# A change to a kernel

A Trainium2 kernel in Tile for eight cores. Each change is traced through the code before it is run; then its result is given, and at the end why.

## The inputs

From the reference program:

~~~python
D_MODEL = 2048
BATCH = 1
SEQ = 256
DEPTH = 2
CHUNK = 64
N_META = 16
D_FF = 4 * D_MODEL
MIX_WIDTH = D_MODEL
POOL_WIDTH = MIX_WIDTH // 2
POOL_WINDOWS = (2, 4, 8, 16)
POOL_GROUP = POOL_WIDTH // len(POOL_WINDOWS)
SSM_WIDTH = MIX_WIDTH - POOL_WIDTH
SSM_GROUP_CH = 16
SSM_GROUPS = SSM_WIDTH // SSM_GROUP_CH
SSM_STATE = 64
DT_MIN = 0.001
DT_MAX = 0.1
HEAD_DIM = 128
N_HEADS = D_MODEL // HEAD_DIM
N_KV_HEADS = 4
KV_GROUP = N_HEADS // N_KV_HEADS
IDX_HEADS = 16
IDX_DIM = 64
ROPE_THETA = 500000.0
ROPE_FRAC = 4
TOPK_MAX = 256
Q_BLOCK = 128
EPS = 1e-6
N_EVEN = (DEPTH + 1) // 2
N_ODD = DEPTH // 2
Q_W = N_HEADS * HEAD_DIM
KV_W = N_KV_HEADS * HEAD_DIM
IQ_W = IDX_HEADS * IDX_DIM
C_IN_WIDTH = Q_W + 2 * KV_W + IQ_W + IDX_DIM + IDX_HEADS
kernel_name = 'hybrid_pool_s5_dsa_block'
_drawn_inputs = setup_float32
def setup_float32(seed: int = 0) -> dict:
    key = jax.random.key(0)
    ks = jax.random.split(key, 24)
    f32 = jnp.float32
    def nrm(k, shape, s):
        return jax.random.normal(k, shape, f32) * s
    n_idx = jnp.arange(SSM_STATE, dtype=f32)
    return {
        'x': nrm(ks[0], (BATCH, SEQ, D_MODEL), 1.0),
        'meta': nrm(ks[1], (N_META, D_MODEL), 1.0),
        'norm_g': 1.0 + nrm(ks[2], (DEPTH, 4, D_MODEL), 0.02),
        'ab_w_in': nrm(ks[3], (N_EVEN, D_MODEL, MIX_WIDTH), D_MODEL ** -0.5),
        'pool_w': nrm(ks[4], (N_EVEN, len(POOL_WINDOWS), POOL_GROUP, POOL_GROUP), POOL_GROUP ** -0.5),
        'pool_scale': 1.0 + nrm(ks[5], (N_EVEN, POOL_WIDTH), 0.02),
        's5_lambda_re': -0.5 + nrm(ks[6], (N_EVEN, SSM_GROUPS, SSM_STATE), 0.01),
        's5_lambda_im': math.pi * n_idx + nrm(ks[7], (N_EVEN, SSM_GROUPS, SSM_STATE), 0.01),
        's5_log_dt': jax.random.uniform(ks[8], (N_EVEN, SSM_GROUPS), f32, math.log(DT_MIN), math.log(DT_MAX)),
        's5_b_re': nrm(ks[9], (N_EVEN, SSM_GROUPS, SSM_STATE, SSM_GROUP_CH), (2.0 * SSM_GROUP_CH) ** -0.5),
        's5_b_im': nrm(ks[10], (N_EVEN, SSM_GROUPS, SSM_STATE, SSM_GROUP_CH), (2.0 * SSM_GROUP_CH) ** -0.5),
        's5_c_re': nrm(ks[11], (N_EVEN, SSM_GROUPS, SSM_GROUP_CH, SSM_STATE), (2.0 * SSM_STATE) ** -0.5),
        's5_c_im': nrm(ks[12], (N_EVEN, SSM_GROUPS, SSM_GROUP_CH, SSM_STATE), (2.0 * SSM_STATE) ** -0.5),
        's5_d': nrm(ks[13], (N_EVEN, SSM_GROUPS, SSM_GROUP_CH), 1.0),
        's5_w_glu': nrm(ks[14], (N_EVEN, SSM_WIDTH, SSM_WIDTH), SSM_WIDTH ** -0.5),
        'ab_w_out': nrm(ks[15], (N_EVEN, MIX_WIDTH, D_MODEL), MIX_WIDTH ** -0.5),
        'c_w_in': nrm(ks[16], (N_ODD, D_MODEL, C_IN_WIDTH), D_MODEL ** -0.5),
        'c_w_out': nrm(ks[17], (N_ODD, Q_W, D_MODEL), Q_W ** -0.5),
        'mlp_w1': nrm(ks[18], (DEPTH, D_MODEL, D_FF), D_MODEL ** -0.5),
        'mlp_w2': nrm(ks[19], (DEPTH, D_FF, D_MODEL), D_FF ** -0.5),
    }
def setup_float32(seed=0):
    import zlib
    import numpy as np
    out = dict(_drawn_inputs(seed))
    spreads = {}
    factors = {}
    for name, (base, spread) in spreads.items():
        noise = np.random.default_rng([zlib.crc32(name.encode()), seed]).standard_normal(out[name].shape)
        drawn = base * np.exp(spread * noise) if base else spread * noise
        out[name] = __import__('jax').numpy.asarray(drawn.astype(out[name].dtype))
    for name, factor in factors.items():
        out[name] = (out[name] * factor).astype(out[name].dtype)
    return out
def setup_inputs():
    return {k: jnp.asarray(v).astype(jnp.bfloat16) for k, v in setup_float32(0).items()}
~~~

## The kernel

This version passes the check below. Parts that the changes do not touch are left out, as marked.

~~~python
import math
import numpy as np
import ml_dtypes
from concourse import mybir
import concourse.bass as bass
AF = mybir.ActivationFunctionType
OP = mybir.AluOpType
AX = mybir.AxisListType
bf = mybir.dt.bfloat16
hf = mybir.dt.float16
f32 = mybir.dt.float32
ALL = ("core_a", "core_b", "hbm")
G8 = [list(range(8))]
NB = ml_dtypes.bfloat16
T, TX, NM, KT = 272, 256, 16, 16
EPS = 1e-6
NC = 68
L = 4
def input_shard_spec():
    return {
        "x": (None, ALL, None),
        "meta": (ALL, None),
# ... lines 23 to 37 left out
def exch_pos():
    pos = []
    for h in range(2):
        for r in range(8):
            pos.append(2 * r + h)
            pos += [16 + 32 * r + 16 * h + j for j in range(16)]
    return np.array(pos)
def constants():
    pos = exch_pos()
    ident = np.eye(128, dtype=np.float32)
    p128 = np.zeros((128, 128), np.float32)
    for m in range(16):
# ... lines 50 to 57 left out
    for d in (128, 64):
# ... lines 59 to 66 left out
        tabs += [np.tile(c, (128 // d, 1)), np.tile(s, (128 // d, 1))]
    cb = np.concatenate([ident, p128, p64], axis=1).astype(NB)
    ct = np.concatenate(tabs, axis=1).astype(np.float16)
    idx = np.concatenate([np.arange(L + 1), L * np.arange(NC)]).astype(np.float32)
    cf = np.tile(idx[None, :], (128, 1)).astype(np.float32)
# ... lines 72 to 90 left out
    for h in range(2):
        for p in range(128):
            sl[p, h, 16 * h + p % 16] = 1
    return cb, ct, cf, pg.reshape(512, 3 * T).astype(np.float16), al.reshape(256, T), sl.reshape(128, 64)
def kernel(tc, ins, outs):
    from contextlib import ExitStack
    with ExitStack() as st:
        _kernel(tc, ins, outs, st)
def _kernel(tc, ins, outs, st):
    nc = tc.nc
    V, S, P, PE, SP = nc.vector, nc.scalar, nc.gpsimd, nc.tensor, nc.sync
# ... lines 102 to 107 left out
    def ps(dt=f32):
        cnt[0] += 1
        return pp.tile([128, 512 if dt == f32 else 1024], dt, name=f"ps{cnt[0]}", tag="ps")
    early = tc.sbuf_pool(name="early", bufs=1)
    cur = [early.__enter__()]
    def sb(shape, dt, name, tag=None):
        return cur[0].tile(shape, dt, name=name, tag=tag or name)
    def keep(shape, dt, name):
        return pool.tile(shape, dt, name=name)
    def mm(out, l, r, start, stop, **k):
        PE.matmul(out, l, r, start=start, stop=stop, **k)
    fz = pool.tile([128, 512], hf, name="fz")
    fbank = fp.tile([128, 512], f32, name="fbank")
    def fill(n):
        for _ in range(n):
            PE.matmul(fbank[:], fz[:, 0:128], fz[:], start=True, stop=True)
    tog = [0]
    def evac(out, in_):
        tog[0] += 1
        if tog[0] % 2:
            V.tensor_copy(out, in_)
        else:
            S.copy(out, in_)
    cb_n, ct_n, cf_n, pg_n, al_n, sl_n = constants()
    cb_d = nc.inline_tensor(cb_n, name="k_cb")
    ct_d = nc.inline_tensor(ct_n, name="k_ct")
    cf_d = nc.inline_tensor(cf_n, name="k_cf")
    pg_d = nc.inline_tensor(pg_n, name="k_pg")
    al_d = nc.inline_tensor(al_n, name="k_al")
    sl_d = nc.inline_tensor(sl_n, name="k_sl")
    pid = SP.partition_id()
    cb = keep([128, cb_n.shape[1]], bf, "cb")
    ctb = keep([128, 4 * T], hf, "ctb")
    w1t = keep([128, KT, 1024], bf, "w1t")
    w2t = keep([128, 8, 2048], bf, "w2t")
    xown = w2t[0:34, 3, :]
    ws = w2t[:, 4, :].rearrange("p (k c) -> p k c", k=KT)
    wp = w2t[:, 5:7, :].rearrange("p a b -> p (a b)").rearrange("p (k c) -> p k c", k=KT)
    wg = w2t[:, 7, 0:1024].rearrange("p (k c) -> p k c", k=8)
    pw = w2t[:, 7, 1024:1280].rearrange("p (k c) -> p k c", k=2)
    cf = sb([128, L + 1 + NC], f32, "cf")
    ngraw = keep([128, 128], bf, "ngraw")
    lamraw = sb([8, 128], bf, "lamraw")
    ldt = sb([128, 4], bf, "ldt")
    braw = sb([128, 2, 4, 16], bf, "braw")
    craw = sb([128, 2, 2, 64], bf, "craw")
    S.dma_start(out=xown[0:32, :], in_=ins["x"][0])
    S.dma_start(out=xown[32:34, :], in_=ins["meta"][:, :])
    S.dma_start(out=cb[:, 0:128], in_=cb_d[:, 0:128])
    S.dma_start(out=cf[:], in_=cf_d[:, :])
    ldv = ins["s5_log_dt"].rearrange("o (j e) -> o e j", e=2)
    for e in range(2):
        P.dma_start(out=ldt[64 * e : 64 * e + 64, :], in_=ldv[:, e, :].to_broadcast([64, 4]))
    for ri, b in enumerate(("s5_b_re", "s5_b_im")):
        P.dma_start(out=braw[:, ri, :, :], in_=ins[b][0].rearrange("(j e) n c -> (e n) j c", e=2))
    SP.dma_start(out=lamraw[0:4, :], in_=ins["s5_lambda_re"].rearrange("o (j e) n -> (o j) (e n)", e=2))
    SP.dma_start(out=lamraw[4:8, :], in_=ins["s5_lambda_im"].rearrange("o (j e) n -> (o j) (e n)", e=2))
    SP.dma_start(out=ngraw[:], in_=ins["norm_g"].rearrange("l i (k p) -> (l i k) p", p=128))
    wiv = ins["ab_w_in"][0].rearrange("(k p) c -> p k c", p=128)
    for ks in (slice(0, 8), slice(8, 16)):
        SP.dma_start(out=ws[:, ks, :], in_=wiv[:, ks, bass.ds(pid * 128 + 1024, 128)])
        if ks.start == 0:
            for ri, c in enumerate(("s5_c_re", "s5_c_im")):
                SP.dma_start(out=craw[:, ri, 0, :], in_=ins[c][0].rearrange("g c n -> (g c) n"))
    dcol = sb([128, 1], bf, "dcol")
    SP.dma_start(out=dcol[:], in_=ins["s5_d"].rearrange("o g c -> (g c) o"))
    pscol = sb([128, 1], bf, "pscol")
    SP.dma_start(out=pscol[:], in_=ins["pool_scale"].rearrange("o c -> c o"))
    pgt = sb([128, 3, T], hf, "pgt")
    wo = keep([128, 2, 2048], bf, "wo")
    gate_t = keep([1, 128], hf, "gate_t")
    ngate = [0]
    def gate(ap):
        i = ngate[0]
        ngate[0] += 1
        w = 2 if ap.dtype == f32 else 1
        o = gate_t[0:1, 2 * i : 2 * i + w]
        SP.dma_start(out=o.bitcast(ap.dtype) if ap.dtype != hf else o, in_=ap)
    loads = []
    def pump(ap, n=1):
        if loads:
            gate(ap)
        for _ in range(n):
            if loads:
                loads.pop(0)()
    def add(out, in_):
        loads.append(lambda: SP.dma_start(out=out, in_=in_))
    def load_w1(l):
        v = ins["mlp_w1"][l].rearrange("(k p) c -> p k c", p=128)
        for q in range(8):
            add(w1t[:, 2 * q : 2 * q + 2, :], v[:, 2 * q : 2 * q + 2, :])
    def load_w2(l):
        v = ins["mlp_w2"][l].rearrange("(k p) c -> p k c", p=128)
        for q in range(8):
            add(w2t[:, q, :], v[:, q, :])
    ident = cb[:, 0:128]
    p128 = cb[:, 128:256]
    p64 = cb[:, 256:384]
# ... lines 206 to 209 left out
    rsb2 = keep([128, 2, 8, KT * 17], hf, "rsb2")
    rsb = [rsb2[:, h] for h in range(2)]
    agb2 = keep([128, 8, 2, KT * 17], hf, "agb2")
    agb = [agb2[:, :, h, :] for h in range(2)]
    rsc = [rsb2[:, h, :, 0 : KT * 16] for h in range(2)]
    rbuf2 = keep([128, 8, 2, 17], f32, "rbuf2")
    rbuf = [rbuf2[:, :, h, :] for h in range(2)]
    scb = keep([128, 2, T], f32, "scb")
    mbuf = keep([128, 2, T], bf, "mbuf")
    obuf = [agb2[:].bitcast(bf).rearrange("p a h b -> p (a h b)")[:, 2048 * h : 2048 * h + 2048] for h in range(2)]
    shared = [t[:] for t in [ybuf, rsb2, scb, mbuf, agb2, rbuf2]]
    cc = st.enter_context(tc.collective(replica_groups=G8, shared_outs=shared, sems=44))
    sem = iter(cc.sems)
    def a2a(out, in_, pat="R p S f -> S p R f", later=None):
        s = next(sem)
        inc = cc.remote_dma_broadcast_einops(out, in_, remote_sem=s, rearrange=pat)
        if later is None:
            cc.wait_inc(s, inc, acquire=[out])
        else:
            later.append((s, inc, out))
    def gather(out, in_, pat="R p f -> S p R f"):
        s = next(sem)
        inc = cc.remote_dma_broadcast_einops(out, in_, remote_sem=s, repeat=pat)
        cc.wait_inc(s, inc, acquire=[out])
# ... lines 234 to 241 left out
    V.memset(mean1[:], 1.0 / 2048)
    wexp = sb([128, 2, L, 4, 2, 16], hf, "wexp")
    V.memset(wexp[:], 0.0)
    kl = sb([128, L, 128], hf, "kl")
    V.memset(kl[:], 0.0)
    caexp = sb([128, 2, L + 1, 4, 2, 16], hf, "caexp")
    P.memset(caexp[:], 0.0)
    identh = keep([128, 128], hf, "identh")
    ident32 = keep([32, 32], f32, "ident32")
    V.tensor_copy(identh[:], ident)
    V.tensor_copy(ident32[:], ident[0:32, 0:32])
    ops_ = ps(bf)
    for k in range(KT):
        PE.transpose(ops_[:, k * 34 : k * 34 + 34], xown[:, k * 128 : k * 128 + 128], ident[0:34, 0:34])
    lps = ps(bf)
    PE.transpose(lps[:, 0:8], lamraw[:], ident[0:8, 0:8])
    gps = ps(bf)
    PE.transpose(gps[:, 0:128], ngraw[:], ident)
    fill(4)
    lam = sb([128, 2, 4], f32, "lam")
# ... lines 262 to 265 left out
    V.tensor_tensor(
        marg[:],
        dl[:, 0, :].unsqueeze(2).to_broadcast([128, 4, L + 1]),
        cf[:, 0 : L + 1].unsqueeze(1).to_broadcast([128, 4, L + 1]),
        op=OP.mult,
    )
# ... lines 272 to 275 left out
    MAGIC = 1.5 * 2**23
    def turns(eng, lo, n, tag):
        a_ = sb([128, 2, 4, n], f32, f"ang{tag}")
        eng.tensor_tensor(
            a_[:, 1],
            dlp[:].unsqueeze(2).to_broadcast([128, 4, n]),
            cf[:, lo : lo + n].unsqueeze(1).to_broadcast([128, 4, n]),
            op=OP.mult,
        )
        eng.tensor_scalar(a_[:, 0], a_[:, 1], 0.25, None, op0=OP.add)
        yield a_
        r_ = sb([128, 2, 4, n], f32, f"rnd{tag}")
        eng.tensor_scalar(r_[:], a_[:], MAGIC, MAGIC, op0=OP.add, op1=OP.subtract)
        eng.tensor_tensor(a_[:], a_[:], r_[:], op=OP.subtract)
        yield a_
# ... lines 291 to 305 left out
    for h in range(2):
        V.tensor_tensor(
            xs[:, h, :, 1:17], xx[:, h], g0[:, 0].unsqueeze(2).to_broadcast([128, KT, 16]), op=OP.mult
        )
        gather(agb[h], xs[:, h].rearrange("p k j -> p (k j)"))
    sqx = sb([128, 2, KT, 17], bf, "sqx")
    S.activation(sqx[:, :, :, 1:17], xx, AF.Square)
    S.activation(sqx[:, :, :, 0], xm, AF.Square)
    S.copy(craw[:, :, 1, :], craw[:, :, 0, :])
    angb = next(big)
    xms = ps()
    for k in range(KT):
        mm(xms[:, 0:34], mean1[:], sqx[:, :, k, :], k == 0, k == KT - 1)
    xr = sb([128, 2, 17], f32, "xr")
    S.activation(xr[:].rearrange("p h j -> p (h j)"), xms[:, 0:34], AF.Sqrt, bias=epsc[:])
    cps = ps(bf)
    for ri in range(2):
        PE.transpose(cps[:, ri * 128 : ri * 128 + 128], craw[:, ri].rearrange("p d n -> p (d n)"), ident)
    tcnt = [0]
    def tt(a, b, op, shape=(128, 4), eng=None, dt_=f32):
        tcnt[0] += 1
        o = sb(list(shape), dt_, f"tt{tcnt[0]}")
        (eng or V).tensor_tensor(o[:], a, b, op=op)
        return o
    sq2 = tt(lam[:], lam[:], OP.mult, (128, 2, 4))
    den = tt(sq2[:, 0], sq2[:, 1], OP.add)
    V.reciprocal(den[:], den[:])
    lamd = tt(lam[:], den[:].unsqueeze(1).to_broadcast([128, 2, 4]), OP.mult, (128, 2, 4))
    pw2 = sb([128, 2, 4, L + 1], f32, "pw2")
    V.tensor_tensor(pw2[:], mag[:].unsqueeze(1).to_broadcast([128, 2, 4, L + 1]), trig[:], op=OP.mult)
    pw_re, pw_im = pw2[:, 0], pw2[:, 1]
    z2 = sb([128, 2, 4], f32, "z2")
    V.tensor_scalar(z2[:, 0], pw2[:, 0, :, 1], 1.0, None, op0=OP.subtract)
    V.tensor_copy(z2[:, 1], pw2[:, 1, :, 1])
    fa = tt(z2[:], lamd[:, 0].unsqueeze(1).to_broadcast([128, 2, 4]), OP.mult, (128, 2, 4))
    fb = tt(z2[:], lamd[:, 1].unsqueeze(1).to_broadcast([128, 2, 4]), OP.mult, (128, 2, 4))
    fre = tt(fa[:, 0], fb[:, 1], OP.add)
    fim = tt(fa[:, 1], fb[:, 0], OP.subtract)
    V.reciprocal(xr[:], xr[:])
    gather(rbuf2[:].rearrange("p r h j -> p r (h j)"), xr[:].rearrange("p h j -> p (h j)"))
    B4 = (128, 2, 4, 16)
    bx = tt(braw[:], fre[:].unsqueeze(1).unsqueeze(3).to_broadcast(list(B4)), OP.mult, B4)
    by = tt(braw[:], fim[:].unsqueeze(1).unsqueeze(3).to_broadcast(list(B4)), OP.mult, B4)
    bre = tt(bx[:, 0], by[:, 1], OP.subtract, (128, 4, 16))
    bim = tt(bx[:, 1], by[:, 0], OP.add, (128, 4, 16))
    def powers(t, n):
        return t[:, :, 0:n].rearrange("p j k -> p k j").unsqueeze(3).to_broadcast([128, n, 4, 16])
    def over_k(t, n):
        return t.unsqueeze(1).to_broadcast([128, n, 4, 16])
    gate(xr[0:1, 0, 0:1])
    SP.dma_start(out=wp, in_=wiv[:, :, bass.ds((pid // 2) * 256, 256)])
    SP.dma_start(out=cb[:, 128:], in_=cb_d[:, 128:])
    SP.dma_start(out=ctb[:], in_=ct_d[:, :])
    SP.dma_start(out=pgt[:].rearrange("p a b -> p (a b)"), in_=pg_d[bass.ds((pid // 2) * 128, 128), :])
    SP.dma_start(out=pw, in_=ins["pool_w"][0, 0].rearrange("(k p) c -> p k c", p=128))
    SP.dma_start(out=wg, in_=ins["s5_w_glu"][0].rearrange("(k p) c -> p k c", p=128))
    for i in range(2):
        SP.dma_start(out=wo[:, i, :], in_=ins["ab_w_out"][0][bass.ds(pid * 128 + 1024 * i, 128), :])
    load_w1(0)
    load_w2(0)
    for _ in range(1):
        loads.pop(0)()
    dec = sb([128, 2, 4, NC], f32, "dec")
    for i in range(2):
        P.tensor_copy(dec[:, i], mag[:, :, L : L + 1].to_broadcast([128, 4, NC]))
    P.memset(dec[:, :, :, 0], 0.0)
    cn = sb([128, 2, 4, 16], f32, "cn")
    cpv = cps[:, 0:256].rearrange("p (i j e c) -> p i j e c", i=2, j=4, e=2)
    for e in range(2):
        r = slice(64 * e, 64 * e + 64)
        S.copy(cn[r, 0], cpv[r, 0, :, e, :])
        S.mul(cn[r, 1], cpv[r, 1, :, e, :], -1.0)
    trigb = sb([128, 2, 4, NC], f32, "trigb")
    S.activation(trigb[:], angb[:], AF.Sin, scale=6.283185)
    S.activation(warm[:, 0:1], epsc[0:1, :], AF.Gelu_apprx_tanh)
    hres = keep([128, 2, KT, 17], f32, "hres")
    S.copy(hres[:, :, :, 1:17], xx)
    S.copy(hres[:, :, :, 0], xm)
    C4 = (128, L + 1, 4, 16)
    q1 = tt(powers(pw_re, L + 1), over_k(cn[:, 0], L + 1), OP.mult, C4, P)
    q2 = tt(powers(pw_im, L + 1), over_k(cn[:, 1], L + 1), OP.mult, C4, P)
    q3 = tt(powers(pw_re, L + 1), over_k(cn[:, 1], L + 1), OP.mult, C4, P)
    q4 = tt(powers(pw_im, L + 1), over_k(cn[:, 0], L + 1), OP.mult, C4, P)
    for e in range(2):
        r = slice(64 * e, 64 * e + 64)
        P.tensor_tensor(caexp[r, 0, :, :, e, :], q1[r], q2[r], op=OP.add)
        P.tensor_tensor(caexp[r, 1, :, :, e, :], q3[r], q4[r], op=OP.subtract)
    W4 = (128, L, 4, 16)
    m1 = tt(powers(pw_re, L), over_k(bre[:], L), OP.mult, W4)
    m2 = tt(powers(pw_im, L), over_k(bim[:], L), OP.mult, W4)
    m3 = tt(powers(pw_re, L), over_k(bim[:], L), OP.mult, W4)
    m4 = tt(powers(pw_im, L), over_k(bre[:], L), OP.mult, W4)
    for e in range(2):
        r = slice(64 * e, 64 * e + 64)
        V.tensor_tensor(wexp[r, 0, :, :, e, :], m1[r], m2[r], op=OP.subtract)
        V.tensor_tensor(wexp[r, 1, :, :, e, :], m3[r], m4[r], op=OP.add)
    cs16 = sb([128, 2, 4, NC], hf, "cs16")
    S.copy(cs16[:], trigb[:])
    dcf = sb([128, 1], f32, "dcf")
    V.tensor_copy(dcf[:], dcol[:])
    pscf = sb([128, 1], f32, "pscf")
    V.tensor_copy(pscf[:], pscol[:])
    av = [agb[h].rearrange("p r (k j) -> p r k j", k=KT) for h in range(2)]
    fill(6)
    ups = ps()
    for h in range(2):
        for k in range(KT):
            mm(ups[:, 136 * h : 136 * h + 136], ws[:, k, :], av[h][:, :, k, :], k == 0, k == KT - 1)
    wl = sb([128, 2, L, 128], hf, "wl")
    wps = ps(hf)
    for ri in range(2):
        for k in range(L):
            o = (ri * L + k) * 128
            PE.transpose(wps[:, o : o + 128], wexp[:, ri, k].rearrange("p j e c -> p (j e c)"), identh[:])
    us = sb([128, NC, L], hf, "us")
    usf = us[:].rearrange("p c s -> p (c s)")
    def to_natural(dst, h):
        m_ = dst[:, 0:16].rearrange("p (r h) -> p h r", h=2)[:, h]
        x_ = dst[:, 16:T].rearrange("p (r h j) -> p h r j", r=8, h=2)[:, h]
        return m_, x_
    for h in range(2):
        m_, x_ = to_natural(usf, h)
        uv = ups[:, 136 * h : 136 * h + 136].rearrange("p (r j) -> p r j", r=8)
        V.tensor_tensor(m_, uv[:, :, 0], rbuf[h][:, :, 0], op=OP.mult)
        V.tensor_tensor(x_, uv[:, :, 1:17], rbuf[h][:, :, 1:17], op=OP.mult)
    V.tensor_copy(wl[:, 0].rearrange("p k m -> p (k m)"), wps[:, 0:512])
    S.copy(wl[:, 1].rearrange("p k m -> p (k m)"), wps[:, 512:1024])
    gsc = sb([128, 2, 4, NC], hf, "gsc")
    cosr, sinr = trigb[:, 0], trigb[:, 1]
    sps = []
    for j in range(4):
        s_ = ps()
        sps.append(s_)
        for ri in range(2):
            for s in range(L):
                mm(
                    s_[:, ri * NC : (ri + 1) * NC],
                    wl[32 * j : 32 * j + 32, ri, L - 1 - s, :],
                    us[32 * j : 32 * j + 32, :, s],
                    s == 0,
                    s == L - 1,
                    tile_position=(32 * j, 0),
                )
    kps = ps()
    for j in range(4):
        for ri in range(2):
            mm(
                kps[32 * j : 32 * j + 32, 0 : L * 32],
                wexp[:, ri, 0, j].rearrange("p e c -> p (e c)"),
                caexp[:, ri, 0:L, j].rearrange("p k e c -> p k (e c)"),
                ri == 0,
                ri == 1,
                tile_position=(0, 32 * j),
            )
    for j in range(4):
        r = slice(32 * j, 32 * j + 32)
        S.copy(kl[r, :, 32 * j : 32 * j + 32], kps[r, 0 : L * 32].rearrange("p (k m) -> p k m", k=L))
    upT = sb([128, 2, 2, 136], hf, "upT")
    ups2 = []
    for c in range(2):
        tp = ps()
        ups2.append(tp)
        for h in range(2):
            for k in range(KT):
                mm(tp[:, 136 * h : 136 * h + 136], wp[:, k, c * 128 : c * 128 + 128], av[h][:, :, k, :], k == 0, k == KT - 1)
    wrot = sb([128, 2, 4, NC], f32, "wrot")
    for j in range(4):
        v = sps[j][:, 0 : 2 * NC].rearrange("p (i c) -> p i c", i=2)
        t1 = wk.tile([128, 2, NC], f32, name="t1")
        t2 = wk.tile([128, 2, NC], f32, name="t2")
        V.tensor_tensor(t1[:], v, cosr[:, j, :].unsqueeze(1).to_broadcast([128, 2, NC]), op=OP.mult)
        V.tensor_tensor(t2[:], v, sinr[:, j, :].unsqueeze(1).to_broadcast([128, 2, NC]), op=OP.mult)
        V.tensor_tensor(wrot[:, 0, j, :], t1[:, 0, :], t2[:, 1, :], op=OP.add)
        V.tensor_tensor(wrot[:, 1, j, :], t1[:, 1, :], t2[:, 0, :], op=OP.subtract)
    V.tensor_tensor_scan(
        gsc[:].rearrange("p i j c -> p (i j c)"),
        dec[:].rearrange("p i j c -> p (i j c)"),
        wrot[:].rearrange("p i j c -> p (i j c)"),
        0.0,
        op0=OP.mult,
        op1=OP.add,
    )
    V.scalar_tensor_tensor(kl[:, 0, :], ident, dcf[:, 0:1], kl[:, 0, :], op0=OP.mult, op1=OP.add)
    hst = sb([128, 2, 4, NC], hf, "hst")
    u1 = sb([128, 2, 4, NC], hf, "u1")
    u2 = sb([128, 2, 4, NC], hf, "u2")
    V.tensor_tensor(u1[:], gsc[:], cs16[:, 0].unsqueeze(1).to_broadcast([128, 2, 4, NC]), op=OP.mult)
    V.tensor_tensor(u2[:], gsc[:], cs16[:, 1].unsqueeze(1).to_broadcast([128, 2, 4, NC]), op=OP.mult)
    V.tensor_tensor(hst[:, 0], u1[:, 0], u2[:, 1], op=OP.subtract)
    V.tensor_tensor(hst[:, 1], u1[:, 1], u2[:, 0], op=OP.add)
    yps = ps()
    yv = yps[:, 0:T].rearrange("p (c s) -> p c s", s=L)
    for lag in range(L):
        mm(yv[:, :, lag:L], kl[:, lag, :], us[:, :, 0 : L - lag], lag == 0, False, skip_group_check=True)
    for s in range(L):
        for j in range(4):
            for ri in range(2):
                mm(
                    yv[32 * j : 32 * j + 32, 1:NC, s],
                    caexp[:, ri, s + 1, j].rearrange("p e c -> p (e c)"),
                    hst[:, ri, j, 0 : NC - 1],
                    False,
                    s == L - 1 and ri == 1,
                    tile_position=(0, 32 * j),
                    skip_group_check=True,
                )
    ysend = sb([128, 2, 8, 17], hf, "ysend")
    for h in range(2):
        m_, x_ = to_natural(yps, h)
        S.activation(ysend[:, h, :, 0], m_, AF.Gelu_apprx_tanh)
        S.activation(ysend[:, h, :, 1:17], x_, AF.Gelu_apprx_tanh)
    gather(ybuf[:], ysend[:].rearrange("p h r j -> p (h r j)"))
    pump(ysend[0:1, 0, 0, 0:1], 6)
    for c in range(2):
        tp = ups2[c]
        for h in range(2):
            V.tensor_tensor(
                upT[:, c, h, :].rearrange("p (r j) -> p r j", r=8),
                tp[:, 136 * h : 136 * h + 136].rearrange("p (r j) -> p r j", r=8),
                rbuf[h],
                op=OP.mult,
            )
    utok = sb([128, 3, 256], hf, "utok")
    tp = ps(hf)
    for c in range(2):
        uf = upT[:, c].rearrange("p h n -> p (h n)")
        for t, n in ((0, 128), (1, 128), (2, 16)):
            PE.transpose(tp[0:n, 256 * t + 128 * c : 256 * t + 128 * c + 128], uf[:, 128 * t : 128 * t + n], identh[:])
    S.copy(utok[:, 0:2, :].rearrange("p a b -> p (a b)"), tp[:, 0:512])
    S.copy(utok[0:16, 2, :], tp[0:16, 512:768])
    fill(3)
    diff = sb([128, 2, T], hf, "diff")
    for c in range(2):
        tp = ps()
        cs = slice(c * 128, c * 128 + 128)
        mm(tp[:, 0:T], utok[:, 0, cs], pgt[:, 0, :], True, False)
        mm(tp[:, 0:T], utok[:, 1, cs], pgt[:, 1, :], False, False)
        mm(tp[:, 0:T], utok[0:16, 2, cs], pgt[0:16, 2, :], False, True)
        evac(diff[:, c, :], tp[:, 0:T])
    fill(3)
    tp = ps()
    for c in range(2):
        mm(tp[:, 0:T], pw[:, c, :], diff[:, c, :], c == 0, c == 1)
    ypool = sb([128, T], hf, "ypool")
    V.tensor_scalar(ypool[:], tp[:, 0:T], pscf[:, 0:1], None, op0=OP.mult)
    yhalf = sb([128, T], hf, "yhalf")
    V.tensor_scalar(yhalf[:], ysend[:].rearrange("p h r j -> p (h r j)"), 0.5, None, op0=OP.mult)
    fill(5)
    zps = ps()
    for r in range(8):
        mm(zps[:, 0:T], wg[:, r, :], ybuf[:, r, :], r == 0, r == 7)
    th = sb([128, T], hf, "th")
    S.activation(th[:], zps[:, 0:T], AF.Tanh, scale=0.5)
    yg = sb([128, T], hf, "yg")
    V.scalar_tensor_tensor(yg[:], th[:], 1.0, yhalf[:], op0=OP.add, op1=OP.mult)
    S.activation(warm[:, 1:2], epsc[0:1, :], AF.Sqrt)
    def run(main, *sides):
        sides = list(sides)
        n = 0
        for _ in main:
            n += 1
            for it in sides:
                if n >= it[0]:
                    next(it[1], None)
        for it in sides:
            for _ in it[1]:
                pass
    def groups(n, g):
        return [(i, min(g, n - i)) for i in range(0, n, g)]
    def project(h, nt, kts, lhs, rhs, recv, tag, pumps=(), cuts=(KT,)):
        n = 8 * nt
        c0, later = 0, []
        send = wk.tile([128, 8, KT, nt], hf, name=f"send{tag}", tag="send")
        for m0, g in groups(KT, 512 // n):
            t_ = ps()
            for i in range(g):
                for k in range(kts):
                    mm(t_[:, i * n : (i + 1) * n], lhs(k, m0 + i), rhs(k), k == 0, k == kts - 1)
                if i < g - 1:
                    yield
# ... lines 586 to 589 left out
            if m0 in pumps:
                pump(send[0:1, 0, m0, 0:1], pumps[m0])
            if m0 + g in cuts:
                c1 = m0 + g
# ... lines 594 to 604 left out
    def gains(l, gi):
        return gT[:, l, gi, :].unsqueeze(2)
    def rsqrt(src, nt, tag):
        r_ = wk.tile([128, nt], f32, name=f"r{tag}", tag="r", bufs=4)
        S.activation(r_[:], src, AF.Sqrt, bias=epsc[:])
        V.reciprocal(r_[:], r_[:])
        return r_
    def residual(
        h, nt, recv, l, gi, res, hn, tag, nxt=None, out=None, rout=None, pads=2, lp=(0, 0), cuts=(KT,), gcuts=(KT,)
    ):
        S3 = [128, KT, nt]
        def parts(c):
            return [(a, b, [128, b - a, nt]) for a, b in zip((0,) + tuple(c), c)]
        if nxt:
            gg = wk.tile([128, KT], f32, name=f"gg{tag}", tag="gg")
            V.tensor_tensor(gg[:], gT[:, l, gi, :], gT[:, nxt[0], nxt[1], :], op=OP.mult)
            rg = wk.tile(S3, f32, name=f"rg{tag}", tag="rg")
            V.tensor_tensor(rg[:], res, gains(*nxt).to_broadcast(S3), op=OP.mult)
        yield
        sq = wk.tile(S3, bf, name=f"sq{tag}", tag="sq")
        mg = wk.tile(S3, f32, name=f"mg{tag}", tag="mg")
        if nxt:
            mgg = wk.tile(S3, f32, name=f"mgg{tag}", tag="mgg")
        for a, b, sh in parts(cuts):
            mp = ps()
            mv = mp[:, 0 : (b - a) * nt].rearrange("p (k j) -> p k j", j=nt)
            for r in range(8):
                mm(mp[:, 0 : (b - a) * nt], ident, recv[:, r, a * nt : b * nt], r == 0, r == 7)
            S.activation(sq[:, a:b], mv, AF.Square)
            if nxt:
                V.tensor_tensor(mgg[:, a:b], mv, gg[:, a:b].unsqueeze(2).to_broadcast(sh), op=OP.mult)
            if b < KT:
                V.tensor_tensor(mg[:, a:b], mv, gains(l, gi)[:, a:b].to_broadcast(sh), op=OP.mult)
                yield
        V.tensor_tensor(mg[:, a:b], mv, gains(l, gi)[:, a:b].to_broadcast(sh), op=OP.mult)
        yield
        t_ = ps()
        for k in range(KT):
            mm(t_[:, 0:nt], mean1[:], sq[:, k, :], k == 0, k == KT - 1)
        r_ = rsqrt(t_[:, 0:nt], nt, tag)
        if nxt:
            a_ = wk.tile(S3, hf, name=f"as{tag}", tag="as")
            for a, b, sh in parts(gcuts):
                V.tensor_tensor(mgg[:, a:b], mgg[:, a:b], r_[:].unsqueeze(1).to_broadcast(sh), op=OP.mult)
                V.tensor_tensor(a_[:, a:b], mgg[:, a:b], rg[:, a:b], op=OP.add)
                gather(out[:, :, a * nt : b * nt], a_[:, a:b].rearrange("p k j -> p (k j)"))
            if lp[0]:
                pump(a_[0:1, KT - 1, 0:1], lp[0])
            yield
            gcuts = (KT,)
        for a, b, sh in parts(gcuts):
            V.tensor_tensor(mg[:, a:b], mg[:, a:b], r_[:].unsqueeze(1).to_broadcast(sh), op=OP.mult)
            V.tensor_tensor(hn[:, a:b], mg[:, a:b], res[:, a:b], op=OP.add)
        if nxt:
            sq = wk.tile(S3, bf, name=f"sr{tag}", tag="sq")
            S.activation(sq[:], hn, AF.Square)
        yield
        for _ in range(pads):
            yield
        if nxt:
            t_ = ps()
            for k in range(KT):
                mm(t_[:, 0:nt], mean1[:], sq[:, k, :], k == 0, k == KT - 1)
            r_ = rsqrt(t_[:, 0:nt], nt, tag + "r")
            gather(rout, r_[:])
            last[0] = r_[0:1, 0:1]
            yield
    def mlp_up(h, nt, src, rb, f_, tag, pumps=(), cuts=(0, KT)):
        n = 8 * nt
        v = src.rearrange("p r (k j) -> p r k j", k=KT)
        for m0, g in groups(8, 512 // n):
            t_ = ps()
            for a, b in zip(cuts, cuts[1:]) if m0 == 0 else [(0, KT)]:
                for i in range(g):
                    for k in range(a, b):
                        m = m0 + i
                        mm(
                            t_[:, i * n : (i + 1) * n],
                            w1t[:, k, m * 128 : m * 128 + 128],
                            v[:, :, k, :],
                            k == 0 and (i == 0 or m0 > 0 or len(cuts) == 2),
                            k == KT - 1,
                            skip_group_check=True,
                        )
                    if i < g - 1 and b == KT:
                        yield
            rl = wk.tile([128, g * n], hf, name=f"rl{tag}{m0}", tag="rl", bufs=3)
            S.activation(rl[:], t_[:, 0 : g * n], AF.Relu)
            rv = rl[:].rearrange("p (m r j) -> p m r j", m=g, r=8)
            V.tensor_tensor(rv, rv, rb.unsqueeze(1).to_broadcast([128, g, 8, nt]), op=OP.mult)
            V.tensor_tensor(f_[:, m0 : m0 + g, :].rearrange("p m n -> p (m n)"), rl[:], rl[:], op=OP.mult)
            if m0 in pumps:
                pump(f_[0:1, m0, 0:1], pumps[m0])
            yield
    def mlp_down(h, nt, f_, recv, tag, pumps=(), cuts=(KT,)):
        return project(
            h, nt, 8, lambda k, m: w2t[:, k, m * 128 : m * 128 + 128], lambda k: f_[:, k, :], recv, tag, pumps, cuts
        )
    def each(*gens):
        for g in gens:
            yield from g
    def drain(*gens):
        run(each(*gens))
    def chains(a, b):
        next(a)
        fill(1)
        next(a)
        fill(2)
        next(a)
        fill(2)
        next(b), next(a)
        fill(2)
        next(b), next(b)
        fill(3)
    def after_r(n):
        pump(last[0], n)
        yield
    w0 = []
    for h in range(2):
        hs = slice(136 * h, 136 * h + 136)
        srcs = (ypool, yg)
        w0.append(
            project(
                h, 17, 2, lambda k, m: wo[:, k, m * 128 : m * 128 + 128], lambda k, hs=hs: srcs[k][:, hs], rsb[h],
                f"a{h}", ({}, {15: 1})[h], ((9, KT), (KT,))[h],
            )
        )
    hs0 = [keep([128, KT, 17], f32, f"h0{h}") for h in range(2)]
    hs1 = [keep([128, KT, 17], f32, f"h1{h}") for h in range(2)]
    rs = [
        residual(h, 17, rsb[h], 0, 1, hres[:, h], hs0[h][:], f"b{h}", (0, 2), agb[h], rbuf[h], 0, ((1, 0), (0, 0))[h],
            cuts=((9, KT), (KT,))[h], gcuts=((8, KT), (KT,))[h]) for h in range(2)
    ]
    next(rs[0]), next(rs[1])
    drain(*w0)
    early.__exit__(None, None, None)
    cur[0] = st.enter_context(tc.sbuf_pool(name="late", bufs=1, reuse_waits="tile"))
    cw = ins["c_w_in"][0].rearrange("(k p) c -> p k c", p=128)
    cqi = sb([128, KT, 128], bf, "cqi")
    cki = sb([128, KT, 2, 64], bf, "cki")
    cwi = sb([128, KT, 16], bf, "cwi")
    cq = sb([128, KT, 256], bf, "cq")
    ckv = sb([128, KT, 2, 128], bf, "ckv")
    alt = sb([32, T], f32, "alt")
    cwo = sb([128, 2, 2048], bf, "cwo")
    half_k = [slice(0, 8), slice(8, 16)]
    for ks in half_k:
        add(cqi[:, ks], cw[:, ks, bass.ds(pid * 128 + 3072, 128)])
    add(cki[:, :, 0, :], cw[:, :, 4096:4160])
    add(cwi[:], cw[:, :, 4160:4176])
    for i in range(2):
        for ks in half_k:
            add(ckv[:, ks, i, :], cw[:, ks, bass.ds((pid // 2) * 128 + 2048 + 512 * i, 128)])
    for ks in half_k:
        add(cq[:, ks], cw[:, ks, bass.ds(pid * 256, 256)])
    sel = sb([128, 2, 32], f32, "sel")
    add(sel[:].rearrange("p a b -> p (a b)"), sl_d[:, :])
    add(alt[:], al_d[bass.ds(pid * 32, 32), :])
    for k in range(2):
        add(cwo[:, k, :], ins["c_w_out"][0, k * 128 : k * 128 + 128, :])
    load_w1(1)
    load_w2(1)
    ff = [wk.tile([128, 8, 136], hf, name=f"f0{h}", tag="f") for h in range(2)]
    chains(*rs)
    run(
        each(*[mlp_up(h, 17, agb[h], rbuf[h], ff[h], f"e{h}", (), ((0, 8, KT), (0, KT))[h]) for h in range(2)]),
        (1, rs[0]),
        (3, each(rs[1], after_r(15))),
    )
    rs = [
        residual(h, 17, rsb[h], 0, 3, hs0[h][:], hs1[h][:], f"g{h}", (1, 0), agb[h], rbuf[h], 3) for h in range(2)
    ]
    next(rs[0]), next(rs[1])
    drain(mlp_down(0, 17, ff[0], rsb[0], "f0"))
    V.tensor_copy(cki[:, :, 1, :], cki[:, :, 0, :])
    run(mlp_down(1, 17, ff[1], rsb[1], "f1", {0: 2}), (6, rs[0]))
    def proj(h, w, meta, t_=None):
        t_ = t_ or ps()
        lo = 0 if meta else 1
        n = 8 * (17 - lo)
        for k in range(KT):
            mm(t_[:, 0:n], w(k), av[h][:, :, k, lo:17], k == 0, k == KT - 1)
        return t_[:, 0:n].rearrange("p (r j) -> p r j", r=8)
    def rope(dst, src, perm, ct, st_, n, tag, mid=None):
        t_ = ps()
        mm(t_[:, 0 : 8 * n], perm, src, True, True)
        a_ = wk.tile([128, 8, n], hf, name=f"ro{tag}", tag=f"ro{n}")
        b_ = wk.tile([128, 8, n], hf, name=f"rb{tag}", tag=f"rb{n}")
        V.tensor_tensor(a_[:], src, ct, op=OP.mult)
        if mid:
            mid()
        V.tensor_tensor(b_[:], t_[:, 0 : 8 * n].rearrange("p (r j) -> p r j", r=8), st_, op=OP.mult)
        V.tensor_tensor(dst, a_[:], b_[:], op=OP.add)
    kiT = sb([128, 2, 8, 17], hf, "kiT")
    qiT = sb([128, 2, 8, 16], hf, "qiT")
# ... lines 800 to 803 left out
    raw17 = lambda n_: wk.tile([128, 8, 17], hf, name=n_, tag="raw17", bufs=3)
    raw16 = lambda n_: wk.tile([128, 8, 16], hf, name=n_, tag="raw16", bufs=3)
    def indexer(h):
        t_ = proj(h, lambda k: cki[:, k].rearrange("p a b -> p (a b)"), True)
        xk = raw17(f"xki{h}")
        V.tensor_tensor(xk[:], t_, rbuf[h], op=OP.mult)
        yield
        t_ = proj(h, lambda k: cqi[:, k, :], False)
        xq = raw16(f"xqi{h}")
        S.copy(xq[:], t_)
        rope(kiT[:, h], xk[:], p64, c64[:, h], s64[:, h], 17, f"ki{h}")
        yield
        t_ = ps()
        for k in range(KT):
            mm(t_[0:16, 0:128], cwi[:, k, :], av[h][:, :, k, 1:17], k == 0, k == KT - 1)
        wt = wk.tile([16, 128], hf, name=f"wt{h}", tag="wt")
        S.copy(wt[:], t_[0:16, 0:128])
        if h == 1:
            relus(0)
# ... lines 823 to 827 left out
        t_ = ps(hf)
        PE.transpose(t_[:, 0:16], wt[:], identh[0:16, 0:16])
        S.copy(wi[:, h, :], t_[:, 0:16])
        yield
    def keys(h):
        t_ = proj(h, lambda k: ckv[:, k, 0, :], True)
        x_ = raw17(f"xk{h}")
        V.tensor_tensor(x_[:], t_, rbuf[h], op=OP.mult)
        yield
        t_ = proj(h, lambda k: ckv[:, k, 1, :], True)
        V.tensor_tensor(vT[:, h], t_, rbuf[h], op=OP.mult)
        rope(kT[:, h], x_[:], p128, c128[:, h], s128[:, h], 17, f"k{h}")
        yield
    sc = 128 ** -0.5
    def queries(h):
        xs_ = []
        for e in range(2):
            t_ = proj(h, lambda k: cq[:, k, e * 128 : e * 128 + 128], False)
            x_ = raw16(f"xq{h}{e}")
            V.scalar_tensor_tensor(x_[:], t_, sc, rbuf[h][:, :, 1:17], op0=OP.mult, op1=OP.mult)
            xs_.append(x_)
            yield
        for e in range(2):
            rope(qT[:, e, h], xs_[e][:], p128, c128[:, h, :, 1:17], s128[:, h, :, 1:17], 16, f"q{h}{e}")
        yield
# ... lines 853 to 857 left out
    def relus(h):
        for e in (1, 0):
            t_ = ps()
            r = slice(64 * e, 64 * e + 64)
            mm(t_[:, 0:T], qiT[r, h].rearrange("p r j -> p (r j)"), kif[r, :], True, True, tile_position=(64 * e, 0))
            x_ = wk.tile([128, T], f32, name=f"sr{h}{e}", tag=f"sr{e}")
            if e:
                S.activation(x_[:], t_[:, 0:T], AF.Relu)
                rl[h, 1] = x_
            else:
                rl[h, 0] = (x_, t_)
    def heads(h):
        V.tensor_copy(wsel[:, h, :], wi[:, h, bass.ds(pv * 2, 2)])
    def first_head(h):
        x_, t_ = rl[h, 0]
        V.tensor_scalar(x_[:], t_[:, 0:T], 0.0, wsel[:, h, 0:1], op0=OP.max, op1=OP.mult)
    def scores(h):
        x0, x1 = rl[h, 0][0][:], rl[h, 1][:]
        if h:
            V.scalar_tensor_tensor(scs[:, h, :], x1, wsel[:, h, 1:2], x0, op0=OP.mult, op1=OP.add)
        else:
            P.tensor_scalar(x1, x1, wsel[:, h, 1:2], None, op0=OP.mult)
            P.tensor_tensor(scs[:, h, :], x1, x0, op=OP.add)
    run(each(indexer(0), keys(0), queries(0)), (2, each(rs[1], after_r(4))))
    heads(0)
    drain(indexer(1))
# ... lines 884 to 888 left out
    a2a(scb[:].rearrange("p h f -> p (h f)"), scs[:].rearrange("p h f -> p (h f)"), "R (S p) f -> S (R p) f")
    pump(scs[0:1, 1, 0:1], 6)
    def best():
        t_ = ps()
        mm(t_[0:32, 0:T], ident32[0:32, 0:32], alt[:], True, False)
        fill(2)
        for h in range(2):
            mm(t_[0:32, 0:T], sel[:, h, :], scb[:, h, :], False, h == 1)
        work = sb([32, T], f32, "work")
        cur_ = t_[0:32, 0:T]
        for i in range(8):
            m8 = wk.tile([32, 8], f32, name="m8")
# ... lines 901 to 907 left out
        for h in range(2):
            gather(mbuf[:, h, :], mask[16 * h : 16 * h + 16, :], "R p f -> S (R p) f")
        pump(mask[0:1, 0:1], 4)
        yield
    oT = [sb([128, 2, 128], hf, f"oT{h}") for h in range(2)]
    kf = kT[:].rearrange("p h r j -> p (h r j)")
    HE = [(h, e) for h in range(2) for e in range(2)]
    lg = {}
    def logits(h):
        for e in range(2):
            t_ = ps()
            lg[h, e] = t_
            mm(t_[:, 0:T], qT[:, e, h].rearrange("p r j -> p (r j)"), kf, True, False)
        yield
    def queries1():
# ... lines 923 to 933 left out
        for e in range(2):
# ... lines 935 to 937 left out
            a_ = wk.tile([128, 8, 16], hf, name=f"ro1{e}", tag="ro16")
            b_ = wk.tile([128, 8, 16], hf, name=f"rb1{e}", tag="rb16")
# ... lines 940 to 967 left out
    for _ in range(2):
# ... lines 969 to 978 left out
    for h, e in HE:
        nm = wk.tile([128, 1], f32, name=f"nm{h}{e}", tag="nm", bufs=4)
        V.tensor_reduce(nm[:], lg[h, e][:, 0:T], axis=AX.X, op=OP.max, negate=True)
        pr = wk.tile([128, T], hf, name=f"pr{h}{e}", tag="pr", bufs=4)
        sm = wk.tile([128, 1], f32, name=f"sm{h}{e}", tag="sm", bufs=4)
# ... lines 984 to 989 left out
    for h, e in HE:
# ... lines 991 to 993 left out
        pts[h, e] = (tp, wk.tile([68, 4, 128], hf, name=f"pt{h}{e}", tag="pt", bufs=4))
    def weighted(h):
        for e in range(2):
            tp, pt = pts[h, e]
            (V.tensor_copy, S.copy)[e](pt[:].rearrange("p i d -> p (i d)"), tp[0:68, 0:512])
        for e in range(2):
            t_ = ps()
            for i in range(4):
                mm(t_[:, 0:128], vtok[:, i, :], pts[h, e][1][:, i, :], i == 0, i == 3)
            (V.tensor_copy, S.copy)[e](oT[h][:, e, :], t_[:, 0:128])
        yield
    def c_out(h):
        return project(h, 16, 2, lambda k, m: cwo[:, k, m * 128 : m * 128 + 128], lambda k: oT[h][:, k, :], rsc[h], f"k{h}", (), ((8, KT), (KT,))[h])
    drain(weighted(0))
    rs = rs2
# ... lines 1009 to 1011 left out
    ff = [wk.tile([128, 8, 128], hf, name=f"f1{h}", tag="f") for h in range(2)]
# ... lines 1013 to 1018 left out
    def finish(h):
        hb = wk.tile([128, KT, 16], bf, name=f"hb{h}", tag="hb")
# ... lines 1021 to 1024 left out
        ot = wk.tile([16, 2048], bf, name=f"ot{h}", tag="send")
# ... lines 1026 to 1053 left out
~~~

## The check

Each version is built for the chip and then run in the instruction-level simulator with its race detector on. The run must end, and the outputs must be finite and agree with the reference within bounds. A version can fail by a data race, a semaphore race, a deadlock, NaN or inf, wrong values, a read of memory that it has not written, or a refusal by the build. The simulator fills memory that was never written with NaN and refuses most reads of bytes that still belong to an earlier tile. Tile gives a tile its slot at its first write; tiles of one tag take their slots in the order in which the code first writes them, while other ready work may be reordered; a deadlock over slots is found when the kernel is built.

## Change 1, to the kernel above

~~~diff
--- before.py
+++ after.py
@@ -154,10 +154,10 @@
     S.dma_start(out=xown[0:32, :], in_=ins["x"][0])
     S.dma_start(out=xown[32:34, :], in_=ins["meta"][:, :])
     S.dma_start(out=cb[:, 0:128], in_=cb_d[:, 0:128])
-    S.dma_start(out=cf[:], in_=cf_d[:, :])
     ldv = ins["s5_log_dt"].rearrange("o (j e) -> o e j", e=2)
     for e in range(2):
         P.dma_start(out=ldt[64 * e : 64 * e + 64, :], in_=ldv[:, e, :].to_broadcast([64, 4]))
+    P.dma_start(out=cf[:], in_=cf_d[:, :])
     for ri, b in enumerate(("s5_b_re", "s5_b_im")):
         P.dma_start(out=braw[:, ri, :, :], in_=ins[b][0].rearrange("(j e) n c -> (e n) j c", e=2))
     SP.dma_start(out=lamraw[0:4, :], in_=ins["s5_lambda_re"].rearrange("o (j e) n -> (o j) (e n)", e=2))
@@ -341,13 +341,13 @@
     fb = tt(z2[:], lamd[:, 1].unsqueeze(1).to_broadcast([128, 2, 4]), OP.mult, (128, 2, 4))
     fre = tt(fa[:, 0], fb[:, 1], OP.add)
     fim = tt(fa[:, 1], fb[:, 0], OP.subtract)
-    V.reciprocal(xr[:], xr[:])
-    gather(rbuf2[:].rearrange("p r h j -> p r (h j)"), xr[:].rearrange("p h j -> p (h j)"))
     B4 = (128, 2, 4, 16)
     bx = tt(braw[:], fre[:].unsqueeze(1).unsqueeze(3).to_broadcast(list(B4)), OP.mult, B4)
     by = tt(braw[:], fim[:].unsqueeze(1).unsqueeze(3).to_broadcast(list(B4)), OP.mult, B4)
     bre = tt(bx[:, 0], by[:, 1], OP.subtract, (128, 4, 16))
     bim = tt(bx[:, 1], by[:, 0], OP.add, (128, 4, 16))
+    V.reciprocal(xr[:], xr[:])
+    gather(rbuf2[:].rearrange("p r h j -> p r (h j)"), xr[:].rearrange("p h j -> p (h j)"))
     def powers(t, n):
         return t[:, :, 0:n].rearrange("p j k -> p k j").unsqueeze(3).to_broadcast([128, n, 4, 16])
     def over_k(t, n):
@@ -363,7 +363,7 @@
         SP.dma_start(out=wo[:, i, :], in_=ins["ab_w_out"][0][bass.ds(pid * 128 + 1024 * i, 128), :])
     load_w1(0)
     load_w2(0)
-    for _ in range(1):
+    for _ in range(2):
         loads.pop(0)()
     dec = sb([128, 2, 4, NC], f32, "dec")
     for i in range(2):
@@ -403,6 +403,8 @@
     S.copy(cs16[:], trigb[:])
     dcf = sb([128, 1], f32, "dcf")
     V.tensor_copy(dcf[:], dcol[:])
+    dd = sb([128, 128], hf, "dd")
+    V.tensor_scalar(dd[:], ident, dcf[:, 0:1], None, op0=OP.mult)
     pscf = sb([128, 1], f32, "pscf")
     V.tensor_copy(pscf[:], pscol[:])
     av = [agb[h].rearrange("p r (k j) -> p r k j", k=KT) for h in range(2)]
@@ -412,11 +414,11 @@
         for k in range(KT):
             mm(ups[:, 136 * h : 136 * h + 136], ws[:, k, :], av[h][:, :, k, :], k == 0, k == KT - 1)
     wl = sb([128, 2, L, 128], hf, "wl")
-    wps = ps(hf)
+    wps = [ps(hf), ps(hf)]
     for ri in range(2):
         for k in range(L):
-            o = (ri * L + k) * 128
-            PE.transpose(wps[:, o : o + 128], wexp[:, ri, k].rearrange("p j e c -> p (j e c)"), identh[:])
+            o = k * 128
+            PE.transpose(wps[ri][:, o : o + 128], wexp[:, ri, k].rearrange("p j e c -> p (j e c)"), identh[:])
     us = sb([128, NC, L], hf, "us")
     usf = us[:].rearrange("p c s -> p (c s)")
     def to_natural(dst, h):
@@ -428,8 +430,8 @@
         uv = ups[:, 136 * h : 136 * h + 136].rearrange("p (r j) -> p r j", r=8)
         V.tensor_tensor(m_, uv[:, :, 0], rbuf[h][:, :, 0], op=OP.mult)
         V.tensor_tensor(x_, uv[:, :, 1:17], rbuf[h][:, :, 1:17], op=OP.mult)
-    V.tensor_copy(wl[:, 0].rearrange("p k m -> p (k m)"), wps[:, 0:512])
-    S.copy(wl[:, 1].rearrange("p k m -> p (k m)"), wps[:, 512:1024])
+    V.tensor_copy(wl[:, 0].rearrange("p k m -> p (k m)"), wps[0][:, 0:512])
+    S.copy(wl[:, 1].rearrange("p k m -> p (k m)"), wps[1][:, 0:512])
     gsc = sb([128, 2, 4, NC], hf, "gsc")
     cosr, sinr = trigb[:, 0], trigb[:, 1]
     sps = []
@@ -485,7 +487,6 @@
         op0=OP.mult,
         op1=OP.add,
     )
-    V.scalar_tensor_tensor(kl[:, 0, :], ident, dcf[:, 0:1], kl[:, 0, :], op0=OP.mult, op1=OP.add)
     hst = sb([128, 2, 4, NC], hf, "hst")
     u1 = sb([128, 2, 4, NC], hf, "u1")
     u2 = sb([128, 2, 4, NC], hf, "u2")
@@ -495,8 +496,9 @@
     V.tensor_tensor(hst[:, 1], u1[:, 1], u2[:, 0], op=OP.add)
     yps = ps()
     yv = yps[:, 0:T].rearrange("p (c s) -> p c s", s=L)
+    mm(yv, dd[:], us[:], True, False, skip_group_check=True)
     for lag in range(L):
-        mm(yv[:, :, lag:L], kl[:, lag, :], us[:, :, 0 : L - lag], lag == 0, False, skip_group_check=True)
+        mm(yv[:, :, lag:L], kl[:, lag, :], us[:, :, 0 : L - lag], False, False, skip_group_check=True)
     for s in range(L):
         for j in range(4):
             for ri in range(2):
@@ -515,7 +517,7 @@
         S.activation(ysend[:, h, :, 0], m_, AF.Gelu_apprx_tanh)
         S.activation(ysend[:, h, :, 1:17], x_, AF.Gelu_apprx_tanh)
     gather(ybuf[:], ysend[:].rearrange("p h r j -> p (h r j)"))
-    pump(ysend[0:1, 0, 0, 0:1], 6)
+    pump(ysend[0:1, 0, 0, 0:1], 4)
     for c in range(2):
         tp = ups2[c]
         for h in range(2):
~~~

### Trace

1. The hunks in order.
   - Hunk 1: the load of `cf` moves from the `S` queue to the `P` queue, after the two `ldt` loads.
   - Hunk 2: `V.reciprocal(xr)` and the gather into `rbuf2` move below `bx, by, bre, bim`.
   - Hunk 3: `range(1)` becomes `range(2)`, so two entries of `loads` are popped at once.
   - Hunk 4: a new tile `dd` [128,128] fp16 in the early pool, written by VectorE from `ident` and `dcf`.
   - Hunks 5 and 6: `wps` becomes two tiles of tag `ps`, each with 512 fp16 columns used.
   - Hunk 7: the `scalar_tensor_tensor` that added D to `kl[:, 0, :]` is removed.
   - Hunk 8: a matmul of `dd` and `us` opens the group in `yps`; lag 0 loses its start flag.
   - Hunk 9: the pump after `ysend` drops from 6 to 4.

2. `P.dma_start(out=cf[:], in_=cf_d[:, :])`: both sides are fp32, so nothing is cast. Is `cf` written before its first read? The load is still traced ahead of the `marg` product and of `turns`, the printed readers. Tile derives the wait from the tile access, whichever queue issues. Closed.

3. Moved reciprocal: `xr` is written by the `Sqrt` activation above both positions. Between the old and new place only `bx` to `bim` stand, and none names `xr` or `rbuf2`. The gather still precedes `gate(xr[0:1, 0, 0:1])` and the `us` products that read `rbuf[h]`. The order of `next(sem)` calls is unchanged, since no other gather lies between. Closed.

4. `dd`: `ident` is `cb[:, 0:128]` in bf16, loaded at the start, and `dcf[:, 0:1]` is an fp32 per-partition scalar written by the line above. VectorE may take both. All 128 columns are written before the matmul reads them. The growth is 256 bytes per partition.

5. The `yps` group: `mm(yv, dd[:], us[:], True, False, ...)` has output [128, 68, 4], that is 272 columns of one bank, with K = 128 and fp16 on both sides. It covers every column that the old lag 0 covered. The Trainium skill's PSUM page states that a start matmul clears the written bits of the bank in the quadrants it writes and sets those of its columns, so lags 0 to 3 and the `caexp` matmuls then add. The value is K0·u + D·u, as before with D inside `kl[:, 0, :]`. `dd` is diagonal, so its transposition by the matmul changes nothing. The removed VectorE line leaves `kl` written by the `S.copy` from `kps` and the memset, which lag 0 still waits for by its tile read.

6. `wps`: for `ri` 0 and 1 the transposes fill columns 0–127 up to 384–511 of their own tile. The evacuations read `wps[0][:, 0:512]` and `wps[1][:, 0:512]`, exactly those bytes. Does one more `ps` tile make a cycle? The tag's count is in left-out lines. The first writes run `ups`, `wps[0]`, `wps[1]`, four `sps`, `kps`, two `ups2`, `yps`. `ups` is freed by the `us` products, the two `wps` by their copies and the `sps` by the rotations. None of these releases waits for a later `ps` tile. No cycle shows.

7. Load queue, by index. `load_w1(0)` gives 0–7 and `load_w2(0)` gives 8–15. The late `add` calls give `cqi` 16–17, `cki` 18, `cwi` 19, `ckv` 20–23, `cq` 24–25, `sel` 26, `alt` 27, `cwo` 28–29, then layer 1's weights from 30. The totals popped, before and after the change:
   - direct pops: 1, now 2;
   - pump after `ysend`: 7, now 6;
   - `project` a1 with `{15: 1}`: 8, now 7;
   - `lp` (1, 0) in residual b0: 9, now 8;
   - `after_r(15)`: 24, now 23;
   - `mlp_down` f1 with `{0: 2}`: 26, now 25;
   - `after_r(4)`: 30, now 29.

   The hunks add one and remove two, so every later total listed is one load behind. Some `project` lines are left out; the printed part holds its `pumps` handling.

8. Is any reader now traced ahead of its load? `w1t` chunk 7 is index 7, popped by `lp` in the third `next(a)` of `chains`, before `mlp_up` starts. That closes. `mlp_down` reads `w2t`, indices 8–15; 23 loads are out by then. That closes as well. `cki`, index 18, is loaded before its VectorE copy.

9. The early halves of attention: 25 loads are out when `run(each(indexer(0), keys(0), queries(0)), ...)` begins. `indexer(0)` reads `cqi`, `cki` and `cwi`, indices up to 19. `keys(0)` reads `ckv`, up to index 23, which the first of the two pops in f1 supplies. `queries(0)` reads `cq[:, k, ...]` for k = 0 to 15. Index 24 gives k = 0–7; index 25, k = 8–15, is still in `loads`.

10. Does `after_r(4)` pop index 25 before `queries(0)` reads it? The side entry is `(2, each(rs[1], after_r(4)))`. `rs[1]` of g has `nxt`, one cut and `pads` = 3. Its yields are: 1 after `rg`; 2 after `mg`; 3 after the gather; 4 after `sr`; 5–7 pads; 8 after the second gather. Yield 1 was taken by `next(rs[1])`. `run` calls `next` on the side at n = 2, 3, and so on.

    The printed main yields are three for `indexer(0)`, two for `keys(0)` and three for `queries(0)`, so n ends at 8. The indexer's left-out lines follow `if h == 1: relus(0)`, and more yields there for h = 0 are not shown. At n = 2 to 8 the seven calls take yields 2 to 8. `after_r` is first entered by the closing `for _ in it[1]`, after the main generator has ended.

11. So both `proj` calls of `queries(0)` are traced before index 25. With e = 0, k = 7 reads written bytes, while k = 8 reads `cq[:, 8, 0:128]`, which no instruction has written under that name. Before the change the total was exactly 26 there, so the passing code had no slack. The later DMA cannot help: Tile orders it behind the matmuls as a write after a read. Even one more main yield would enter `after_r` only after the last `cq` read, which precedes the final yield of `queries`.

12. What do those bytes hold? `cq` is in the late pool, opened after `early.__exit__`, so they are leftovers of earlier tiles or never written. Either is a refused or unwritten read. Later points lag too: `cwo` needs indices 28–29 and 29 are out after `after_r(4)`, but the pump of 6 follows before `c_out`.

13. Weighing: the D-term matmul and the split `wps` hold. The lost load is certain on every schedule, because it is the traced program order. The forecast is a read of unwritten or stale bytes in `cq[:, 8:16]` by `queries(0)`; NaN in the logits would be the same fault seen later. The residual doubt is a pop in left-out lines.

Verdict before the run: it reads memory that it has not written, or goes out of bounds (chance of passing: 5 in 100).

### Result

The version read memory that it had not written, or went out of bounds.

~~~text
concourse.bass_interp.WorkerFailure: Worker process crashed during simulation: 1 (exit code 1), 2 (exit code 1), 3 (exit code 1), 4 (exit code 1), 5 (exit code 1), 6 (exit code 1), 7 (exit code 1), 8 (exit code 1)
Worker 1 raised RuntimeError: Attempt to read data for sbuf tensor cq_780 (id: 116) accessed memory that's potentially conflicting with
- sqx_231 (line 114, id: 48)
~~~

## Trying a fix

Steps 7 to 12 found it: `cq_780` is the late tile whose second half, index 25, `queries(0)` reads before its load, and `sqx_231` the early tile whose leftover bytes lie there. One more pop is needed before that read; 5 after `ysend` keeps `range(2)` and restores every later total.

~~~diff
--- before.py
+++ after.py
@@ -518,5 +518,5 @@
         S.activation(ysend[:, h, :, 1:17], x_, AF.Gelu_apprx_tanh)
     gather(ybuf[:], ysend[:].rearrange("p h r j -> p (h r j)"))
-    pump(ysend[0:1, 0, 0, 0:1], 4)
+    pump(ysend[0:1, 0, 0, 0:1], 5)
     for c in range(2):
         tp = ups2[c]
~~~

Two direct pops and five after `ysend` make 7, the passing version's total, so 26 loads are out before `queries(0)` and both halves of `cq` are written before their readers. The gates keep their number and slots. The build had already placed the extra `wps` tile and `dd`, so no deadlock or space refusal is left. What remains is a fault after `queries(0)` that the crash hid, or rounding from the separate D matmul; both look small. Chance of passing: 93 in 100.

The patched version passed the check.

The run confirms the cure on the simulator, not on a chip: `cq[:, 8:16]` is again loaded ahead of its readers. No wait is added; every load from index 6 on leaves the list one pop earlier than in change 1, as in the passing version. It gives up one of the two pops that the change took from the pump after `ysend`; the `dd` matmul and the split `wps` stay. `after_r(16)` in place of `after_r(15)` would have kept the 4, and was not tried.

## Why change 1 failed

The rule comes from the code: a load leaves the list only through `loads.pop(0)()`, and program order fixes which data a read gets. Exactly enough pops ahead of `queries(0)`, with none to spare, protected these lines before the change.

A chip would be harmed too. By the code the load is issued after the matmuls that need it, so half of the contraction would use stale bytes.

The trace in hindsight. Steps 7 and 9 to 11 decided it, and they hold. The message settles what step 12 left open: the bytes were stale ones of an earlier tile. The failure and the passing run of the patched version agree with a count in which no pop in the left-out lines made up the missing one. Step 10 counted the yields of `indexer(0)` with lines left out; up to two more for h = 0 would leave both `proj` calls of `queries(0)` ahead of `after_r(4)`, and a third would still leave the first ahead of it. Step 6 formed no slot count for `ps`; the build found no deadlock there. No second fault showed.

To carry over. When a change alters how many entries a shared load list releases at any point, sum the pops up to each later reader and compare with the highest entry it needs, taking side generators in the order in which they are traced.
